# A change to a kernel

A Trainium2 kernel in raw Bass. Each change is traced through the code before it is run; then its result is given, and at the end why.

## The inputs

From the reference program:

~~~python
D_MODEL = 1024
BATCH = 1
SEQ = 256
DEPTH = 2
CHUNK = 64
Q_BLOCK = 128
N_A_LAYERS = DEPTH // 2
N_B_LAYERS = DEPTH - N_A_LAYERS
DIFF_HEAD_DIM = 64
DIFF_V_DIM = 2 * DIFF_HEAD_DIM
DIFF_HEADS = D_MODEL // DIFF_V_DIM
DIFF_WIDTH = DIFF_HEADS * DIFF_V_DIM
MLA_NOPE_DIM = 128
MLA_ROPE_DIM = 64
MLA_V_DIM = 128
MLA_HEADS = D_MODEL // MLA_V_DIM
MLA_Q_RANK = 384
MLA_KV_RANK = 256
ROPE_BASE = 10000.0
N_EXPERTS = 32
N_GROUPS = 8
TOP_K = 2
EXPERT_FF = 256
NORM_EPS = 1e-5
DEEPNORM_ALPHA = (2 * DEPTH) ** 0.25
DEEPNORM_BETA = (8 * DEPTH) ** -0.25
kernel_name = 'hybrid_diffattn_mla_moe_deepnorm'
_drawn_inputs = setup_inputs
def setup_inputs(seed: int = 0) -> dict:
    key = jax.random.key(seed)
    ks = jax.random.split(key, 19)
    d = D_MODEL
    def nrm(k, shape, scale):
        return jax.random.normal(k, shape, dtype=jnp.float32) * scale
    return {
        'x': nrm(ks[0], (BATCH, SEQ, d), 1.0),
        'diff_w_qkv': nrm(ks[1], (N_A_LAYERS, d, 3 * DIFF_WIDTH), d ** -0.5),
        'diff_lambda': nrm(ks[2], (N_A_LAYERS, 4, DIFF_HEAD_DIM), 0.1),
        'diff_subln_g': 1.0 + nrm(ks[3], (N_A_LAYERS, DIFF_V_DIM), 0.01),
        'diff_w_o': nrm(ks[4], (N_A_LAYERS, DIFF_WIDTH, d), DEEPNORM_BETA * DIFF_WIDTH ** -0.5),
        'mla_w_kv_a': nrm(ks[5], (d, MLA_KV_RANK + MLA_ROPE_DIM), d ** -0.5),
        'mla_kv_norm_g': 1.0 + nrm(ks[6], (MLA_KV_RANK,), 0.01),
        'mla_w_kv_b': nrm(ks[7], (MLA_KV_RANK, MLA_HEADS * (MLA_NOPE_DIM + MLA_V_DIM)), MLA_KV_RANK ** -0.5),
        'mla_w_q_a': nrm(ks[8], (N_B_LAYERS, d, MLA_Q_RANK), d ** -0.5),
        'mla_q_norm_g': 1.0 + nrm(ks[9], (N_B_LAYERS, MLA_Q_RANK), 0.01),
        'mla_w_q_b': nrm(ks[10], (N_B_LAYERS, MLA_Q_RANK, MLA_HEADS * (MLA_NOPE_DIM + MLA_ROPE_DIM)), MLA_Q_RANK ** -0.5),
        'mla_w_o': nrm(ks[11], (N_B_LAYERS, MLA_HEADS * MLA_V_DIM, d), DEEPNORM_BETA * (MLA_HEADS * MLA_V_DIM) ** -0.5),
        'router_w': nrm(ks[12], (d, N_EXPERTS), d ** -0.5),
        'router_b': nrm(ks[13], (N_EXPERTS,), 0.01),
        'moe_w_gate': nrm(ks[14], (DEPTH, N_EXPERTS, d, EXPERT_FF), d ** -0.5),
        'moe_w_up': nrm(ks[15], (DEPTH, N_EXPERTS, d, EXPERT_FF), d ** -0.5),
        'moe_w_down': nrm(ks[16], (DEPTH, N_EXPERTS, EXPERT_FF, d), DEEPNORM_BETA * EXPERT_FF ** -0.5),
        'ln_g': 1.0 + nrm(ks[17], (DEPTH, 2, d), 0.01),
        'ln_b': nrm(ks[18], (DEPTH, 2, d), 0.01),
    }
def setup_inputs(seed=0):
    import zlib
    import numpy as np
    out = dict(_drawn_inputs(seed))
    spreads = {}
    factors = {'diff_subln_g': 8.0, 'mla_kv_norm_g': 8.0, 'mla_q_norm_g': 8.0}
    for name, (base, spread) in spreads.items():
        noise = np.random.default_rng([zlib.crc32(name.encode()), seed]).standard_normal(out[name].shape)
        drawn = base * np.exp(spread * noise) if base else spread * noise
        out[name] = jnp.asarray(drawn.astype(out[name].dtype))
    for name, factor in factors.items():
        out[name] = (out[name] * factor).astype(out[name].dtype)
    return out
~~~

## The kernel

This version passes the check below. Parts that the changes do not touch are left out, as marked.

~~~python
import math
from contextlib import ExitStack
import numpy as np
import concourse.bass as bass
from concourse import mybir
F32 = mybir.dt.float32
F32R = mybir.dt.float32r
BF16 = mybir.dt.bfloat16
I32 = mybir.dt.int32
ALU = mybir.AluOpType
ACT = mybir.ActivationFunctionType
AX = mybir.AxisListType
P = 128
SEQ = 256
TT = SEQ // P
D = 1024
KD = D // P
# ... lines 18 to 20 left out
HEADS = 8
# ... lines 22 to 25 left out
EXPERTS, GROUPS, FF = 32, 8, 256
PER_GROUP = EXPERTS // GROUPS
WIN = 64
ROUNDS = SEQ // WIN
PAIRS = EXPERTS // 2
SLOTS = 3
# ... lines 32 to 37 stand in the diff
CONST = {}
_at = 0
for _name, _n in (("ident", P), ("ones", P), ("dist", 3 * P), ("mask", 3 * P), ("cos", TT * 32), ("sin", TT * 32),
                  ("ecol", ROUNDS * PAIRS), ("rowc", 1), ("w8", GROUPS), ("w32", EXPERTS), ("key", EXPERTS)):
# ... lines 42 to 44 left out
def shape_constants():
    c = np.zeros((P, CONSTS + P), np.float32)
    def put(name, a):
        lo, hi = CONST[name]
# ... lines 49 to 78 left out
        self.sems, self.totals, self.layer = sems, totals, layer
# ... lines 80 to 83 left out
def build(nc, consts, x, diff_w_qkv, diff_lambda, diff_subln_g, diff_w_o, mla_w_kv_a, mla_kv_norm_g, mla_w_kv_b,
          mla_w_q_a, mla_q_norm_g, mla_w_q_b, mla_w_o, router_w, router_b, moe_w_gate, moe_w_up, moe_w_down,
          ln_g, ln_b, out):
    with ExitStack() as ctx:
# ... lines 88 to 95 left out
        ring, ring_r = zip(*(sb_and_rounded(f"ring{s}", [P, SLOT]) for s in range(SLOTS)))
        xs = sb("x_res", [P, TT, D])
        xT, xT_r = sb_and_rounded("x_T", [P, KD, SEQ])
        work, work_r = sb_and_rounded("work", [P, 8192])
        scratch = sb("scratch", [P, 1920])
        cst = sb("cst", [P, CONSTS])
        tri_b = sb("tri_b", [P, P], BF16)
        ones_b = sb("ones_b", [P, P], BF16)
        zeros_b = sb("zeros_b", [P, 512], BF16)
# ... lines 105 to 118 left out
        offs = sb("window_offsets", [P, ROUNDS * EXPERTS + 2], I32)
        ident, ones = (cst[:, slice(*CONST[n])] for n in ("ident", "ones"))
        dist, mask = (cst[:, slice(*CONST[n])] for n in ("dist", "mask"))
        cos, sin = (cst[:, slice(*CONST[n])].rearrange("p (t f) -> p t f", t=TT) for n in ("cos", "sin"))
        ecol, rowc = (cst[:, slice(*CONST[n])] for n in ("ecol", "rowc"))
        w8, w32, ekey = (cst[:, slice(*CONST[n])] for n in ("w8", "w32", "key"))
        tri_f = work[:, 8064:8192]
        psum = ctx.enter_context(nc.psum_tensor("psum", [P, 8, 512], F32))
# ... lines 127 to 139 left out
        v = work[:, 6144:8192].rearrange("p (t n) -> p t n", t=TT)
        o_sb = qz[:, :, 0, :]
        o_sq = qz[:, :, 1, :]
# ... lines 143 to 150 stand in the diff
        kva = ring[1][:, 0:2560].rearrange("p (k n) -> p k n", k=KD)
        qa = ring[1][:, 2560:5632].rearrange("p (k n) -> p k n", k=KD)
        qb = ring[1][:, 5632:10240].rearrange("p (k n) -> p k n", k=QR // P)
        kvb = ring[2][:, 0:4096].rearrange("p (k n) -> p k n", k=KVR // P)
# ... lines 155 to 159 left out
        kr_raw = work[:, 7424:7552].rearrange("p (t n) -> p t n", t=TT)
        kr2 = work[:, 7552:7808].rearrange("p (t n) -> p t n", t=TT)
        sq_junk = work[:, 7808:8192]
        qr_raw = xT[:, 0:4, :].rearrange("p a b -> p (a b)").rearrange("p (t h d) -> p t h d", t=TT, h=HEADS)
        qr_rot = xT[:, 4:8, :].rearrange("p a b -> p (a b)").rearrange("p (t h d) -> p t h d", t=TT, h=HEADS)
        cqT = scratch[:, 0:768].rearrange("p (k t) -> p k t", k=QR // P)
        ckvT = scratch[:, 768:1280].rearrange("p (k t) -> p k t", k=KVR // P)
# ... lines 167 to 174 stand in the diff
        xsT = work[:, 0:KD * XW].rearrange("p (k s) -> p k s", k=KD)
        xg = work[:, KD * XW:KD * XW + SLOTS * KD * P].rearrange("p (b k c) -> p b k c", b=SLOTS, k=KD)
        top = work[:, KD * XW + 2 * KD * P:KD * XW + 3 * KD * P]
# ... lines 178 to 185 left out
        def xs_hi(t, k):
            part, first = (0, 0) if t == 0 else (1 + k // 4, 4 * (k // 4))
            return hi_parts[part][:, k - first, :]
        onehot_r = xT_r[:, 0:4, :].rearrange("p a b -> p (a b)").rearrange("p (t s) -> p t s", t=TT)
# ... lines 190 to 218 left out
        cast_ready, zeroed, lam_ready, lam_exp = (sem(n) for n in ("cast_ready", "zeroed", "lam_ready", "lam_exp"))
        totals = {"ps": 4, "sb": KD}
# ... lines 221 to 223 left out
        totals = {"sc_ps": 2 * HEADS, "sc_read": 2 * HEADS, "mx_ready": 2 * HEADS, "e_ready": 4 * HEADS,
                  "r_ready": HEADS, "e1_scaled": 2 * HEADS, "p_ready": 2 * HEADS, "pt_ps": HEADS, "pt_sb": HEADS,
                  "o_ps": HEADS, "o_sb": HEADS}
        sems = {n: sem(n) for n in totals}
        at = [Phase(sems, totals, l) for l in range(2)]
        sq_ready, ss_ready, sd_ready, rs_ready = sem("sq_ready"), sem("ss_ready"), sem("sd_ready"), sem("rs_ready")
        on_dve, on_pool, ot_ps, ot_sb = sem("on_dve"), sem("on_pool"), sem("ot_ps"), sem("ot_sb")
        o_lo_ready = sem("o_lo_ready")
        wo_ps = [sem(f"wo_ps{l}") for l in range(2)]
        totals = {"var": TT, "sd": TT, "rstd": TT, "norm": TT + 1, "x_dve": 1, "x_pool": 1}
# ... lines 234 to 242 stand in the diff
                  "ht_sb": PAIRS, "y_ps": PAIRS, "y_act": PAIRS, "y_dve": PAIRS, "g_part": 2 * PAIRS,
                  "g_ready": PAIRS, "c_ps": PAIRS, "sum_ps": 1}
        sems = {n: sem("moe_" + n) for n in totals}
        mo = [Phase(sems, totals, l) for l in range(2)]
# ... lines 247 to 253 left out
        dve_chain, act_chain, pool_chain = sem("dve_chain"), sem("act_chain"), sem("pool_chain")
# ... lines 255 to 266 left out
        def overflows(eng, l):
            eng.wait_ge(*mo[l]("offs_ready", 1))
            n = eng.value_load(offs[0:1, ROUNDS * EXPERTS:ROUNDS * EXPERTS + 1], min_val=0, max_val=SEQ)
            return n > WIN
        def routing():
            c, at_ = {}, 0
# ... lines 273 to 281 stand in the diff
            shape = [P, heads, 32]
            c = cos[:, t, :].unsqueeze(1).broadcast_to(shape)
            s = sin[:, t, :].unsqueeze(1).broadcast_to(shape)
            lo, hi = slice(0, 32), slice(32, 64)
            link(eng.tensor_tensor(dst[:, :, lo], src[:, :, lo], c, ALU.mult))
# ... lines 287 to 293 left out
        def _(sp):
# ... lines 295 to 389 left out
            sp.wait_ge(out_done, 16 * TT)
        @block.tensor
# ... lines 392 to 400 stand in the diff
                        last = pe.transpose(psum[:, 4 + k // 2, at_:at_ + P], xs[:, t, k::KD], ident)
                        if t and k % 2:
# ... lines 403 to 422 left out
            def diff_attention():
# ... lines 424 to 452 left out
                pe.wait_ge(zeroed, 2)
                def scores(h):
                    if h >= 2:
                        pe.wait_ge(*s("sc_read", 2 * (h - 1)))
                    for c in range(2):
                        bank = psum[:, 2 * (h % 2) + c, :]
                        mm(bank[:, 0:P], qz[:, h, c, 0:P], kT[:, h, 0:P], True, True)
                        mm(bank[:, P:3 * P], qz[:, h, c, P:SEQ], kT[:, h, :], True, True).then_inc(s["sc_ps"], 1)
                def transposes(h):
                    pe.wait_ge(*s("p_ready", 2 * (h + 1)))
# ... lines 463 to 469 stand in the diff
                    pe.wait_ge(*s("pt_sb", h + 1))
                    if h >= 2:
# ... lines 472 to 489 stand in the diff
                            last = pe.transpose(psum[:, 4 + b, a:a + P], o_sb[:, h, t * P:(t + 1) * P], ident)
                    last.then_inc(ot_ps, 1)
                pe.wait_ge(ot_sb, 4)
                out_projection(0, wo_a, o_lo_a)
            def mla_attention():
                transpose_x(2)
                pe.wait_ge(ld_qa, 16)
                for t in range(TT):
                    for k in range(KD):
                        last = mm(psum[:, 2 + t, 0:QR], xT[:, k, t * P:(t + 1) * P], qa[:, k, :], k == 0, k == KD - 1)
                    last.then_inc(mq["a_ps"], 1)
# ... lines 501 to 567 left out
                pe.wait_ge(mq["qt_sb"], 4)
                def scores(h):
                    if h >= 2:
                        pe.wait_ge(*s("sc_read", h - 1))
                    bank = psum[:, h % 2, :]
                    mm(bank[:, 0:P], qnT[:, h, 0:P], knT[:, h, 0:P], True, False)
                    mm(bank[:, 0:P], qrz[:, h, 0:P], krT2[:, 0:P], False, True)
                    mm(bank[:, P:3 * P], qnT[:, h, P:SEQ], knT[:, h, :], True, False)
                    mm(bank[:, P:3 * P], qrz[:, h, P:SEQ], krT2, False, True).then_inc(s["sc_ps"], 1)
                def transposes(h):
                    pe.wait_ge(*s("p_ready", 2 * (h + 1)))
# ... lines 579 to 585 stand in the diff
                    pe.wait_ge(*s("pt_sb", h + 1))
                    if h >= 2:
# ... lines 588 to 602 stand in the diff
                m = mo[l]
                transpose_x(2 * l + 1)
                pe.wait_ge(ld_rw[l], 16)
                for k in range(KD):
                    last = mm(psum[0:EXPERTS, 0, 0:SEQ], rw[:, k, :], xT[:, k, :], k == 0, k == KD - 1)
                last.then_inc(m["lgt_ps"], 1)
                pe.wait_ge(*m("lgt_sb", 1))
                for t in range(TT):
# ... lines 611 to 625 stand in the diff
                for k in range(KD):
                    for t in range(TT):
                        for half, part in enumerate((xs_hi(t, k), xs_lo[:, t, k, :])):
                            last = mm(psum[:, k, :], part, onehot_r[:, t, :],
                                      t == 0 and half == 0, t == TT - 1 and half == 1)
                    last.then_inc(m["sort_ps"], 1)
                pe.wait_ge(*m("diag_ready", 8))
                pe.wait_ge(*m("sort_act", 1))
                pe.wait_ge(*m("sort_dve", 1))
                for t in range(TT):
                    last = mm(psum[:, t, :], ones, diag[:, t, :, :].rearrange("p q n -> p (q n)"), True, True)
                last.then_inc(m["row_ps"], 1)
                pe.wait_ge(*m("sort_act", 4))
                pe.wait_ge(*m("sort_dve", 4))
# ... lines 640 to 726 left out
        def _(act):
            chain = Chain(act, act_chain)
# ... lines 729 to 747 left out
            def diff_attention():
# ... lines 749 to 781 left out
                nmx = small[:, 0:8].rearrange("p (b q c) -> p b q c", b=2, q=2)
                sums = small[:, 8:16].rearrange("p (b q c) -> p b q c", b=2, q=2)
                nlr = small[:, 24:28].rearrange("p (b q) -> p b q", b=2)
                part = (slice(0, P), slice(P, 3 * P))
                def exps(h):
# ... lines 787 to 814 stand in the diff
                    act.activation(oT[:, 2 * b:2 * b + 2, :], psum[:, 4 + b, :].rearrange("p (h t) -> p h t", h=2),
                                   ACT.Copy, scale=subg[:, :]).then_inc(x_hi_ready, 1)
            def mla_attention():
                act_xt(2)
                ss, sd = small[:, 0:4], small[:, 4:8]
                for i, (bank, n) in enumerate(((2, QR), (3, QR), (0, KVR), (1, KVR))):
                    act.wait_ge(mq["a_ps"], i + 1)
                    chain(act.activation(sq_junk[:, 0:n], psum[:, bank, 0:n], ACT.Square, accum_out=ss[:, i:i + 1]))
                    act.activation(sd[:, i:i + 1], ss[:, i:i + 1], ACT.Sqrt, scale=1.0 / n, bias=eps[:, :])\
                       .then_inc(mq["sd"], 1)
                act.wait_ge(mq["ct_ps"], 1)
# ... lines 826 to 832 left out
                for g in range(0, 12, 2):
# ... lines 834 to 838 left out
                    elif g < 8:
                        act.copy(knT[:, 2 * (g - 4):2 * (g - 4) + 2, :], src.rearrange("p (h t) -> p h t", h=2))\
                           .then_inc(mq["b_act"], 1)
                    else:
                        act.wait_ge(mq["krt_ps"], 1)
                        act.copy(v[:, (g - 8) // 2, 0:512], src).then_inc(mq["b_act"], 1)
                for b in range(2):
                    act.wait_ge(mq["qt_ps"], b + 1)
                    src = psum[0:ROPE, (7, 4)[b], :].rearrange("p (h t) -> p h t", h=2)
                    act.copy(qrz[0:ROPE, 4 * b:4 * b + 4:2, :], src).then_inc(mq["qt_sb"], 1)
                s = at[1]
                nmx = small[:, 16:20].rearrange("p (b q) -> p b q", b=2)
                sums = small[:, 20:24].rearrange("p (b q) -> p b q", b=2)
# ... lines 852 to 872 stand in the diff
                m = mo[l]
                act_xt(2 * l + 1)
                act.wait_ge(*m("lg_ps", 1))
                act.activation(routing()["score"], psum[:, 1, 0:64], ACT.Sigmoid).then_inc(m["score"], 1)
                for part, (t, k0, k1) in zip(hi_parts, hi_of):
                    act.wait_ge(*ln[2 * l](("x_dve", "x_pool")[t], 1))
                    act.copy(part, xs_tiles(t, k0, k1)).then_inc(m["hi_ready"], 1)
                for k in range(0, KD, 2):
                    act.wait_ge(*m("sort_ps", k + 1))
                    act.copy(xsT[:, k, 0:NSLOT], psum[:, k, :]).then_inc(m["sort_act"], 1)
                act.wait_ge(*m("row_ps", 1))
                for t in range(TT):
                    act.copy(gate_row[:, :, t * P:(t + 1) * P],
                             psum[:, t, 2 * P:4 * P].rearrange("p (j n) -> p j n", j=2)).then_inc(m["row_sb_a"], 1)
                def pair(i, s, first=False):
# ... lines 888 to 894 left out
                    act.copy(hT, psum[:, 7, 0:FF].rearrange("p (k c) -> p k c", k=2)).then_inc(m["ht_sb"], 1)
# ... lines 896 to 931 left out
        def _(dve):
            chain = Chain(dve, dve_chain)
# ... lines 934 to 945 left out
            def layer_norm(n, ready):
                def add(t):
# ... lines 948 to 986 left out
            def diff_attention():
# ... lines 988 to 1020 left out
                chain(dve.tensor_scalar(nlam[:, :], nlam[:, :], LAMBDA_INIT, None, ALU.subtract))
                chain(dve.tensor_scalar(subg[:, :], subg[:, :], 1.0 - LAMBDA_INIT, None, ALU.mult))
                s = at[0]
                nmx = small[:, 0:8].rearrange("p (b q c) -> p b q c", b=2, q=2)
                sums = small[:, 8:16].rearrange("p (b q c) -> p b q c", b=2, q=2)
# ... lines 1026 to 1042 stand in the diff
                    chain(dve.reciprocal(rec[:, h % 2, :, :], sums[:, h % 2, :, :]))
                    dve.tensor_scalar(nlr[:, h % 2, :], rec[:, h % 2, :, 1], nlam[:, :], None, ALU.mult)\
# ... lines 1045 to 1081 stand in the diff
                                             .rearrange("p (h t) -> p h t", h=2), scalar=subg[:, :],
                                             in1=oT[:, 2 * b:2 * b + 2, :], op0=ALU.mult, op1=ALU.subtract)\
                       .then_inc(ot_sb, 1)
                wo_lower(0, wo_a)
            def mla_attention():
# ... lines 1087 to 1089 left out
                sd, rstd = small[:, 4:8], small[:, 8:12]
                for i, (bank, n) in enumerate(((2, QR), (3, QR), (0, KVR), (1, KVR))):
                    dve.wait_ge(mq["sd"], i + 1)
# ... lines 1093 to 1099 left out
                dve.tensor_scalar(cqT[:, 2, :], psum[:, 5, 0:SEQ], qg[:, 2:3], None, ALU.mult).then_inc(mq["ct_sb"], 1)
# ... lines 1101 to 1107 left out
                dve.tensor_copy(kr2[:, :, ROPE:2 * ROPE], kr2[:, :, 0:ROPE]).then_inc(mq["kr_rot"], 1)
                banks = [4, 5, 0, 1, 6, 7, 4, 5, 0, 1, 2, 3]
                for g in range(1, 12, 2):
# ... lines 1111 to 1122 left out
                    else:
                        dve.wait_ge(mq["krt_ps"], 1)
                        dve.wait_ge(mq["qr_rot_pool"], 1)
                        dve.tensor_copy(v[:, (g - 8) // 2, 512:1024], src).then_inc(mq["b_dve"], 1)
                dve.wait_ge(mq["krt_ps"], 1)
                dve.tensor_copy(krT2, psum[:, 6, 0:SEQ]).then_inc(mq["krt_sb"], 1)
                for b in range(2):
                    dve.wait_ge(mq["qt_ps"], b + 1)
                    src = psum[ROPE:P, (7, 4)[b], :].rearrange("p (h t) -> p h t", h=2)
                    dve.tensor_copy(qrz[ROPE:P, 4 * b + 1:4 * b + 4:2, :], src).then_inc(mq["qt_sb"], 1)
                s = at[1]
                nmx = small[:, 16:20].rearrange("p (b q) -> p b q", b=2)
# ... lines 1135 to 1154 stand in the diff
                    dve.tensor_tensor(o_lo_b[:, h, :], psum[:, 4 + h % 2, 0:SEQ], oT[:, h, :], ALU.subtract)\
# ... lines 1156 to 1167 stand in the diff
                m = mo[l]
                dve_xt(2 * l + 1)
                dve.wait_ge(*xt[2 * l + 1]("ps", 4))
                scale_shift(2 * l)
                dve.wait_ge(*m("lgt_ps", 1))
                dve.tensor_copy(logit_T, psum[0:EXPERTS, 0, 0:SEQ]).then_inc(m["lgt_sb"], 1)
                c = routing()
                both = TT * EXPERTS
                def tt(dst, a, b, op):
                    chain(dve.tensor_tensor(dst, a, b, op))
                def te(a):
                    return a.rearrange("p (t e) -> p t e", t=TT)
                def spread(a, n):
                    return a.unsqueeze(2).broadcast_to([P, TT, n])
                def per_tile(a, n):
                    return a.unsqueeze(1).broadcast_to([P, TT, n])
# ... lines 1184 to 1214 left out
                dve.tensor_tensor(c["chosen"], oh[:, 0], oh[:, 1], ALU.add).then_inc(m["m_ready"], 1)
                kg = small[:, 0:8].rearrange("p (q t) -> p q t", q=4)
                slot = small[:, 8:12].rearrange("p (j t) -> p j t", j=2)
                total = small[:, 12:14]
                prod = c["prod"].rearrange("p (j n) -> p j n", j=2)
                oh2 = c["oh"].rearrange("p (j n) -> p j n", j=2)
                def pick(dst, src):
# ... lines 1222 to 1258 stand in the diff
                dve.wait_ge(*m("row_ps", 1))
                dve.wait_ge(*m("row_sb_a", TT))
                for t in range(TT):
                    dve.tensor_scalar(key_row[:, :, t * P:(t + 1) * P],
                                      psum[:, t, 0:2 * P].rearrange("p (j n) -> p j n", j=2), rowc, None,
                                      ALU.subtract).then_inc(m["row_sb_d"], 1)
                dve.wait_ge(*m("row_sb_d", TT))
                def weights(i, r, buf, part, ready, n):
                    at_ = ecol[:, bass.ds(i + r * PAIRS, 1)]
                    dve.scalar_tensor_tensor(out=comb[:, buf, :], in0=key_row[:, 0, :], scalar=at_,
                                             in1=gate_row[:, 0, :], op0=ALU.is_equal, op1=ALU.mult).then_inc(part, 1)
                    dve.scalar_tensor_tensor(out=g_tmp, in0=key_row[:, 1, :], scalar=at_,
                                             in1=gate_row[:, 1, :], op0=ALU.is_equal, op1=ALU.mult).then_inc(part, 1)
# ... lines 1272 to 1309 left out
        def _(pool):
            chain = Chain(pool, pool_chain)
# ... lines 1312 to 1329 left out
            def moe(l):
# ... lines 1331 to 1341 left out
                kg = small[:, 0:8].rearrange("p (q t) -> p q t", q=4)
# ... lines 1343 to 1357 left out
                with pool.If(overflows(pool, l)):
# ... lines 1359 to 1363 left out
                    pool.wait_ge(ov[l]["xg"], 2 * PAIRS * (ROUNDS - 1))
            pool.memset(qz[DH:P, :, 0, :], 0.0).then_inc(zeroed, 1)
            pool.memset(qz[0:DH, :, 1, :], 0.0).then_inc(zeroed, 1)
# ... lines 1367 to 1378 stand in the diff
            pool.wait_ge(*mo[0]("xg_ready", 2 * PAIRS))
            pool.memset(qrz[ROPE:P, 0::2, :], 0.0).then_inc(mq["zeroed"], 1)
            pool.wait_ge(mq["zeroed"], 1)
            pool.memset(qrz[0:ROPE, 1::2, :], 0.0).then_inc(mq["zeroed"], 1)
            pool.wait_ge(mq["zeroed"], 2)
            layer_norm(1)
            pool.wait_ge(mq["qr_raw"], 2)
            rotate(pool, chain, qr_rot[:, 1, :, :], qr_raw[:, 1, :, :], 1, rope_tmp2, HEADS)\
                .then_inc(mq["qr_rot_pool"], 1)
            pool.wait_ge(mq["b_ps"], 4)
# ... lines 1389 to 1409 left out
~~~

## The check

Each version is built for the chip and then run in the instruction-level simulator with its race detector on. The run must end, and the outputs must be finite and agree with the reference within bounds. A version can fail by a data race, a semaphore race, a deadlock, NaN or inf, wrong values, a read of memory that it has not written, or a refusal by the build. The simulator fills memory that was never written with NaN and refuses most reads of bytes that still belong to an earlier tile.

## Change 1, to the kernel above

~~~diff
--- before.py
+++ after.py
@@ -32,6 +32,7 @@
 KEY = 1024
 NSLOT = 2 * SEQ
 BIG = 1e30
+NORM_WAIT, TOP_WAIT, SORT_WAIT = (8, 4), 20, 8
 GU = KD * FF
 DN = (FF // P) * D
 SLOT = 4 * GU + 2 * DN
@@ -143,8 +144,10 @@
         oT = xT_r
         o_lo_a = work_r[:, 0:4096].rearrange("p (h c t) -> p h c t", h=HEADS, c=2)[:, :, 1, :]
         o_lo_b = work_r[:, 0:2048].rearrange("p (h t) -> p h t", h=HEADS)
-        lg = scratch[:, 0:1536].rearrange("p (b c n) -> p b c n", b=2, c=2)
-        aT = scratch[:, 1536:1920]
+        x_flat = xT.rearrange("p k t -> p (k t)")
+        lg = [a.rearrange("p (c n) -> p c n", c=2) for a in (
+            scratch[:, 0:768], scratch[:, 768:1536], x_flat[:, 0:768], x_flat[:, 768:1536])]
+        aT = [scratch[:, 1536:1920], x_flat[:, 1536:1920]]
         lam_in = scratch[:, 0:256].rearrange("p (i d) -> p i d", i=4)
         lam_prod = scratch[:, 256:384].rearrange("p (i d) -> p i d", i=2)
         lam_dot = small[:, 28:30]
@@ -167,8 +170,8 @@
         krT2 = scratch[:, 1280:1536]
         rope_tmp = scratch[:, 1536:1792].rearrange("p (h d) -> p h d", h=HEADS)
         rope_tmp2 = sq_junk[:, 0:256].rearrange("p (h d) -> p h d", h=HEADS)
-        mlg = scratch[:, 0:768].rearrange("p (b n) -> p b n", b=2)
-        pT = scratch[:, 768:1152]
+        mlg = [scratch[:, 0:384], scratch[:, 384:768], scratch[:, 1536:1920]]
+        pT = [scratch[:, 768:1152], ring[2][:, 0:384]]
         gb = [a.rearrange("p (s n) -> p s n", s=2) for a in (
             work[:, 4096:6144], ring[1][:, 10240:SLOT], work[:, 4096:6144], work[:, 0:2048])]
         XW = NSLOT + WIN
@@ -234,9 +237,9 @@
         sems = {n: sem("ln_" + n) for n in totals}
         ln = [Phase(sems, totals, n) for n in range(4)]
         mq = {n: sem("mla_" + n) for n in (
-            "a_ps", "sq", "sd", "rstd", "c_ready", "kr_raw", "kr_rot", "ct_ps", "ct_sb", "qr_ps", "qr_raw", "qr_rot_dve",
-            "qr_rot_pool", "b_ps", "b_sb", "b_act", "b_dve", "qt_ps", "qt_sb", "krt_ps", "krt_sb", "zeroed")}
-        totals = {"lgt_ps": 1, "lgt_sb": 1, "lg_ps": 1, "score": 1, "m_ready": 1, "rank_ps": 1, "offs_ready": 1,
+            "a_ps", "sd", "rstd", "c_ready", "kr_rot", "ct_ps", "ct_sb", "qr_ps", "qr_raw", "qr_rot_dve",
+            "qr_rot_pool", "b_ps", "b_act", "b_dve", "qt_ps", "qt_sb", "krt_ps", "krt_sb", "zeroed")}
+        totals = {"lgt_ps": 1, "lgt_sb": 1, "lg_ps": 1, "score": 1, "m_ready": 1, "cnt_ps": 1, "cnt_sb": 1, "rank_ps": 1, "offs_ready": 1,
                   "iota_ready": 1, "hi_ready": 3, "lo_ready": 3, "hot_ready": TT, "pad_zero": 1, "key_ready": 1, "sort_ps": KD, "sort_act": KD // 2,
                   "sort_dve": KD // 2, "diag_ready": 4 * TT, "row_ps": 1, "row_sb_a": TT, "row_sb_d": TT,
                   "xg_ready": 2 * PAIRS, "gu_ps": PAIRS, "s_ready": PAIRS, "h_ready": PAIRS, "ht_ps": PAIRS,
@@ -273,9 +276,10 @@
             for name, n in (("score", 64), ("sel", 64), ("mx2", 32), ("mn2", 32), ("t1", 16), ("t2", 16), ("t3", 16),
                             ("gs", 16), ("gmax", 2), ("gkey", 16), ("gmask", 16), ("masked", 64), ("m1", 2),
                             ("e1", 64), ("k1", 2), ("oh", 128), ("prod", 128), ("cnt", 32), ("pre", 64),
-                            ("rank", 64), ("start", 64), ("s12", 4), ("chosen", 32)):
+                            ("rank", 64), ("chosen", 32), ("cnt_col", 64)):
                 c[name] = top[:, at_:at_ + n]
                 at_ += n
+            c["cnt_col"] = c["cnt_col"].bitcast(BF16)[0:EXPERTS, :]
             c["chosen"] = c["chosen"].bitcast(BF16).rearrange("p (t e) -> p t e", t=TT)
             return c
         def rotate(eng, link, dst, src, t, tmp, heads):
@@ -392,9 +396,13 @@
         def _(pe):
             def mm(dst, lhsT, rhs, start, stop):
                 return pe.matmul(dst, lhsT, rhs, start=start, stop=stop, skip_group_check=True)
+            def keep_clock(n, bank=4):
+                for _ in range(n):
+                    mm(psum[:, bank, :], zeros_b[:, 0:P], zeros_b[:, :], True, True)
             def transpose_x(n):
                 for t in range(TT):
                     if n:
+                        keep_clock(NORM_WAIT[t], (4, 0)[t])
                         pe.wait_ge(*ln[n - 1]("norm", (1, 3)[t]))
                     for k in range(KD):
                         at_ = (k % 2) * SEQ + t * P
@@ -463,7 +471,7 @@
                     if h >= 2:
                         pe.wait_ge(*s("pt_sb", h - 1))
                     for b in range(3):
-                        last = pe.transpose(psum[:, 4 + h % 2, b * P:(b + 1) * P], lg[:, h % 2, 0, b * P:(b + 1) * P],
+                        last = pe.transpose(psum[:, 4 + h % 2, b * P:(b + 1) * P], lg[h % 4][:, 0, b * P:(b + 1) * P],
                                             ident)
                     last.then_inc(s["pt_ps"], 1)
                 def values(h):
@@ -472,18 +480,23 @@
                         pe.wait_ge(*s("o_sb", h - 1))
                     bank = psum[:, 6 + h % 2, :]
                     hv = slice(h * P, (h + 1) * P)
-                    mm(bank[:, 0:P], aT[:, 0:P], v[:, 0, hv], True, True)
-                    mm(bank[:, P:SEQ], aT[:, P:2 * P], v[:, 0, hv], True, False)
-                    mm(bank[:, P:SEQ], aT[:, 2 * P:3 * P], v[:, 1, hv], False, True).then_inc(s["o_ps"], 1)
-                scores(0)
-                scores(1)
+                    a = aT[h % 2]
+                    mm(bank[:, 0:P], a[:, 0:P], v[:, 0, hv], True, True)
+                    mm(bank[:, P:SEQ], a[:, P:2 * P], v[:, 0, hv], True, False)
+                    mm(bank[:, P:SEQ], a[:, 2 * P:3 * P], v[:, 1, hv], False, True).then_inc(s["o_ps"], 1)
+                for h in range(3):
+                    scores(h)
                 for h in range(HEADS):
+                    if h + 3 < HEADS:
+                        scores(h + 3)
                     transposes(h)
-                    if h + 2 < HEADS:
-                        scores(h + 2)
-                    values(h)
+                    if h >= 1:
+                        values(h - 1)
+                values(HEADS - 1)
                 for b in range(4):
-                    pe.wait_ge((on_dve, on_pool)[b // 2], 1)
+                    pe.wait_ge(on_dve, min(b + 1, 2))
+                    if b >= 2:
+                        pe.wait_ge(on_pool, 1)
                     for h in (2 * b, 2 * b + 1):
                         for t in range(TT):
                             a = (h % 2) * SEQ + t * P
@@ -579,7 +592,7 @@
                     if h >= 2:
                         pe.wait_ge(*s("pt_sb", h - 1))
                     for b in range(3):
-                        last = pe.transpose(psum[:, 2 + h % 2, b * P:(b + 1) * P], mlg[:, h % 2, b * P:(b + 1) * P],
+                        last = pe.transpose(psum[:, 2 + h % 2, b * P:(b + 1) * P], mlg[h % 3][:, b * P:(b + 1) * P],
                                             ident)
                     last.then_inc(s["pt_ps"], 1)
                 def values(h):
@@ -588,15 +601,17 @@
                         pe.wait_ge(o_lo_ready, h - 1)
                     bank = psum[:, 4 + h % 2, :]
                     hv = slice(h * P, (h + 1) * P)
-                    mm(bank[:, 0:SEQ], v[:, 0, hv], pT[:, 0:SEQ], True, False)
-                    mm(bank[:, P:SEQ], v[:, 1, hv], pT[:, SEQ:3 * P], False, True).then_inc(s["o_ps"], 1)
-                scores(0)
-                scores(1)
+                    mm(bank[:, 0:SEQ], v[:, 0, hv], pT[h % 2][:, 0:SEQ], True, False)
+                    mm(bank[:, P:SEQ], v[:, 1, hv], pT[h % 2][:, SEQ:3 * P], False, True).then_inc(s["o_ps"], 1)
+                for h in range(3):
+                    scores(h)
                 for h in range(HEADS):
+                    if h + 3 < HEADS:
+                        scores(h + 3)
                     transposes(h)
-                    if h + 2 < HEADS:
-                        scores(h + 2)
-                    values(h)
+                    if h >= 1:
+                        values(h - 1)
+                values(HEADS - 1)
                 pe.wait_ge(o_lo_ready, HEADS)
                 out_projection(1, wo_b, o_lo_b)
             def moe(l):
@@ -611,15 +626,27 @@
                     last = pe.transpose(psum[:, 1, t * EXPERTS:(t + 1) * EXPERTS], logit_T[:, t * P:(t + 1) * P],
                                         ident[0:EXPERTS, 0:EXPERTS])
                 last.then_inc(m["lg_ps"], 1)
+                pe.wait_ge(cast_ready, 3)
+                keep_clock(TOP_WAIT)
                 pe.wait_ge(*m("m_ready", 1))
-                pe.wait_ge(cast_ready, 3)
                 chosen = routing()["chosen"]
+                count = psum[0:EXPERTS, 3, 0:P]
+                for t in range(TT):
+                    last = mm(count, chosen[:, t, :], ones_b[:, :], t == 0, t == TT - 1)
+                last.then_inc(m["cnt_ps"], 1)
                 rank = psum[:, 2, :]
-                mm(rank[:, 0:32], tri_b[:, :], chosen[:, 0, :], True, True)
-                mm(rank[:, 32:64], tri_b[:, :], chosen[:, 1, :], True, False)
-                mm(rank[:, 32:64], ones_b[:, :], chosen[:, 0, :], False, True)
-                mm(rank[:, 64:96], ones_b[:, :], chosen[:, 0, :], True, False)
-                mm(rank[:, 64:96], ones_b[:, :], chosen[:, 1, :], False, True).then_inc(m["rank_ps"], 1)
+                for at_ in (0, 64):
+                    mm(rank[:, at_:at_ + 32], tri_b[:, :], chosen[:, 0, :], True, at_ == 0)
+                    mm(rank[:, at_ + 32:at_ + 64], tri_b[:, :], chosen[:, 1, :], True, False)
+                    mm(rank[:, at_ + 32:at_ + 64], ones_b[:, :], chosen[:, 0, :], False, at_ == 0)
+                mm(rank[:, 128:160], ones_b[:, :], chosen[:, 0, :], True, False)
+                mm(rank[:, 128:160], ones_b[:, :], chosen[:, 1, :], False, True)
+                pe.wait_ge(*m("cnt_sb", 1))
+                count, before = routing()["cnt_col"], tri_b[0:EXPERTS, 0:EXPERTS]
+                mm(rank[:, 64:96], count, before, False, True)
+                mm(rank[:, 96:128], count, before, False, True)
+                mm(rank[:, 160:192], count, before, True, True).then_inc(m["rank_ps"], 1)
+                keep_clock(SORT_WAIT)
                 pe.wait_ge(*m("hi_ready", 3))
                 pe.wait_ge(*m("lo_ready", 3))
                 pe.wait_ge(*m("hot_ready", TT))
@@ -787,28 +814,38 @@
                     act.wait_ge(*s("mx_ready", 2 * (h + 1)))
                     for c in range(2):
                         for q in range(2):
-                            e = lg[:, h % 2, c, part[q]]
+                            e = lg[h % 4][:, c, part[q]]
                             act.activation(e, e, ACT.Exp, bias=nmx[:, h % 2, q, c:c + 1],
                                            accum_out=sums[:, h % 2, q, c:c + 1]).then_inc(s["e_ready"], 1)
                 def scale_second(h):
                     act.wait_ge(*s("r_ready", h + 1))
                     for q in range(2):
-                        e = lg[:, h % 2, 1, part[q]]
+                        e = lg[h % 4][:, 1, part[q]]
                         act.activation(e, e, ACT.Copy, scale=nlr[:, h % 2, q:q + 1]).then_inc(s["e1_scaled"], 1)
                 def out(h):
                     act.wait_ge(*s("o_ps", h + 1))
                     act.copy(o_sb[:, h, :], psum[:, 6 + h % 2, 0:SEQ]).then_inc(s["o_sb"], 1)
+                def transposed(h):
+                    act.wait_ge(*s("pt_ps", h + 1))
+                    if h >= 2:
+                        act.wait_ge(*s("o_ps", h - 1))
+                    act.copy(aT[h % 2], psum[:, 4 + h % 2, 0:3 * P]).then_inc(s["pt_sb"], 1)
                 exps(0)
+                exps(1)
                 for h in range(HEADS):
                     scale_second(h)
-                    if h + 1 < HEADS:
-                        exps(h + 1)
                     if h >= 1:
-                        out(h - 1)
+                        transposed(h - 1)
+                    if h >= 2:
+                        out(h - 2)
+                    if h + 2 < HEADS:
+                        exps(h + 2)
+                transposed(HEADS - 1)
+                out(HEADS - 2)
                 out(HEADS - 1)
                 wo_upper(wo_a, ld_wo_a)
                 ss, sd = small[:, 32:48], small[:, 48:64]
-                act.wait_ge(ss_ready, 1)
+                act.wait_ge(ss_ready, 2)
                 act.activation(sd, ss, ACT.Sqrt, scale=1.0 / P, bias=eps[:, :]).then_inc(sd_ready, 1)
                 for b in range(4):
                     act.wait_ge(ot_ps, b + 1)
@@ -852,21 +889,28 @@
                 def exps(h):
                     act.wait_ge(*s("mx_ready", 2 * (h + 1)))
                     for q, part in enumerate((slice(0, P), slice(P, 3 * P))):
-                        e = mlg[:, h % 2, part]
+                        e = mlg[h % 3][:, part]
                         act.activation(e, e, ACT.Exp, bias=nmx[:, h % 2, q:q + 1],
                                        accum_out=sums[:, h % 2, q:q + 1]).then_inc(s["e_ready"], 1)
                 def out(h):
                     act.wait_ge(*s("o_ps", h + 1))
                     act.copy(oT[:, h, :], psum[:, 4 + h % 2, 0:SEQ]).then_inc(s["o_sb"], 1)
+                def transposed(h):
+                    act.wait_ge(*s("pt_ps", h + 1))
+                    if h >= 2:
+                        act.wait_ge(*s("o_ps", h - 1))
+                    act.copy(pT[h % 2], psum[:, 2 + h % 2, 0:3 * P]).then_inc(s["pt_sb"], 1)
                 exps(0)
+                exps(1)
                 for h in range(HEADS):
-                    if h + 1 < HEADS:
-                        exps(h + 1)
-                    act.wait_ge(*s("pt_ps", h + 1))
                     if h >= 1:
-                        act.wait_ge(*s("o_ps", h))
-                        out(h - 1)
-                    act.copy(pT, psum[:, 2 + h % 2, 0:3 * P]).then_inc(s["pt_sb"], 1)
+                        transposed(h - 1)
+                    if h >= 2:
+                        out(h - 2)
+                    if h + 2 < HEADS:
+                        exps(h + 2)
+                transposed(HEADS - 1)
+                out(HEADS - 2)
                 out(HEADS - 1)
                 wo_upper(wo_b, ld_wo_b)
             def moe(l):
@@ -1026,17 +1070,18 @@
                 rec = small[:, 16:24].rearrange("p (b q c) -> p b q c", b=2, q=2)
                 nlr = small[:, 24:28].rearrange("p (b q) -> p b q", b=2)
                 def logits(h):
-                    if h >= 2:
-                        dve.wait_ge(*s("pt_ps", h - 1))
+                    if h >= 4:
+                        dve.wait_ge(*s("pt_ps", h - 3))
+                    b = lg[h % 4]
                     for c in range(2):
                         dve.wait_ge(*s("sc_ps", 2 * h + c + 1))
-                        dve.scalar_tensor_tensor(out=lg[:, h % 2, c, :], in0=dist, scalar=-(2.0 ** -(h + 1)),
+                        dve.scalar_tensor_tensor(out=b[:, c, :], in0=dist, scalar=-(2.0 ** -(h + 1)),
                                                  in1=psum[:, 2 * (h % 2) + c, 0:3 * P], op0=ALU.mult, op1=ALU.add)\
                            .then_inc(s["sc_read"], 1)
                     dve.wait_ge(*s("sc_read", 2 * (h + 1)))
-                    dve.tensor_reduce(nmx[:, h % 2, 0, :], lg[:, h % 2, :, 0:P], AX.X, ALU.max, negate=True)\
+                    dve.tensor_reduce(nmx[:, h % 2, 0, :], b[:, :, 0:P], AX.X, ALU.max, negate=True)\
                        .then_inc(s["mx_ready"], 1)
-                    dve.tensor_reduce(nmx[:, h % 2, 1, :], lg[:, h % 2, :, P:3 * P], AX.X, ALU.max, negate=True)\
+                    dve.tensor_reduce(nmx[:, h % 2, 1, :], b[:, :, P:3 * P], AX.X, ALU.max, negate=True)\
                        .then_inc(s["mx_ready"], 1)
                 def reciprocals(h):
                     dve.wait_ge(*s("e_ready", 4 * (h + 1)))
@@ -1045,37 +1090,32 @@
                        .then_inc(s["r_ready"], 1)
                 def probabilities(h):
                     dve.wait_ge(*s("e1_scaled", 2 * (h + 1)))
+                    e = lg[h % 4]
                     for q, part in enumerate((slice(0, P), slice(P, 3 * P))):
-                        dve.scalar_tensor_tensor(out=lg[:, h % 2, 0, part], in0=lg[:, h % 2, 0, part],
-                                                 scalar=rec[:, h % 2, q, 0:1], in1=lg[:, h % 2, 1, part],
-                                                 op0=ALU.mult, op1=ALU.add).then_inc(s["p_ready"], 1)
-                def transposed(h):
-                    dve.wait_ge(*s("pt_ps", h + 1))
-                    if h >= 1:
-                        dve.wait_ge(*s("o_ps", h))
-                    dve.tensor_copy(aT, psum[:, 4 + h % 2, 0:3 * P]).then_inc(s["pt_sb"], 1)
+                        dve.scalar_tensor_tensor(out=e[:, 0, part], in0=e[:, 0, part], scalar=rec[:, h % 2, q, 0:1],
+                                                 in1=e[:, 1, part], op0=ALU.mult, op1=ALU.add)\
+                           .then_inc(s["p_ready"], 1)
                 logits(0)
+                logits(1)
                 for h in range(HEADS):
-                    if h + 1 < HEADS:
-                        logits(h + 1)
                     reciprocals(h)
-                    if h >= 1:
-                        transposed(h - 1)
+                    if h + 2 < HEADS:
+                        logits(h + 2)
                     probabilities(h)
-                transposed(HEADS - 1)
                 ss, sd = small[:, 32:48], small[:, 48:64]
-                dve.wait_ge(*s("o_sb", HEADS))
-                chain(dve.tensor_tensor(o_sq[:, 0:4, :], o_sb[:, 0:4, :], o_sb[:, 0:4, :], ALU.mult))
-                dve.wait_ge(sq_ready, 1)
-                dve.tensor_reduce(ss, o_sq.rearrange("p h (q d) -> p h q d", q=2), AX.X, ALU.add)\
-                   .then_inc(ss_ready, 1)
+                for heads, n in (((0, 6), 6), ((6, 8), 8)):
+                    dve.wait_ge(sq_ready, n)
+                    dve.tensor_reduce(ss[:, 2 * heads[0]:2 * heads[1]],
+                                      o_sq[:, heads[0]:heads[1], :].rearrange("p h (q d) -> p h q d", q=2), AX.X, ALU.add)\
+                       .then_inc(ss_ready, 1)
                 dve.wait_ge(sd_ready, 1)
                 rs = small[:, 32:48].rearrange("p (h q) -> p h q", h=HEADS)
                 dve.reciprocal(small[:, 32:48], sd).then_inc(rs_ready, 1)
                 dve.wait_ge(rs_ready, 1)
-                o4 = o_sb[:, 0:4, :].rearrange("p h (q d) -> p h q d", q=2)
-                dve.tensor_tensor(o4, o4, rs[:, 0:4, :].unsqueeze(3).broadcast_to([P, 4, 2, P]), ALU.mult)\
-                   .then_inc(on_dve, 1)
+                for lo, hi in ((0, 2), (2, 5)):
+                    o4 = o_sb[:, lo:hi, :].rearrange("p h (q d) -> p h q d", q=2)
+                    dve.tensor_tensor(o4, o4, rs[:, lo:hi, :].unsqueeze(3).broadcast_to([P, hi - lo, 2, P]), ALU.mult)\
+                       .then_inc(on_dve, 1)
                 for b in range(4):
                     dve.wait_ge(x_hi_ready, 4 + b + 1)
                     dve.scalar_tensor_tensor(out=o_lo_a[:, 2 * b:2 * b + 2, :], in0=psum[:, 4 + b, :]
@@ -1135,20 +1175,21 @@
                 sums = small[:, 20:24].rearrange("p (b q) -> p b q", b=2)
                 rec = small[:, 24:28].rearrange("p (b q) -> p b q", b=2)
                 def logits(h):
-                    if h >= 2:
-                        dve.wait_ge(*s("pt_ps", h - 1))
+                    if h >= 3:
+                        dve.wait_ge(*s("pt_ps", h - 2))
                     dve.wait_ge(*s("sc_ps", h + 1))
-                    dve.tensor_tensor(mlg[:, h % 2, :], psum[:, h % 2, 0:3 * P], mask, ALU.add)\
-                       .then_inc(s["sc_read"], 1)
+                    dve.tensor_tensor(mlg[h % 3], psum[:, h % 2, 0:3 * P], mask, ALU.add).then_inc(s["sc_read"], 1)
                     dve.wait_ge(*s("sc_read", h + 1))
                     for q, part in enumerate((slice(0, P), slice(P, 3 * P))):
-                        dve.tensor_reduce(nmx[:, h % 2, q:q + 1], mlg[:, h % 2, part], AX.X, ALU.max, negate=True)\
+                        dve.tensor_reduce(nmx[:, h % 2, q:q + 1], mlg[h % 3][:, part], AX.X, ALU.max, negate=True)\
                            .then_inc(s["mx_ready"], 1)
+                def reciprocals(h):
+                    dve.wait_ge(*s("e_ready", 2 * (h + 1)))
+                    dve.reciprocal(rec[:, h % 2, :], sums[:, h % 2, :]).then_inc(s["r_ready"], 1)
                 def probabilities(h):
-                    dve.wait_ge(*s("e_ready", 2 * (h + 1)))
-                    chain(dve.reciprocal(rec[:, h % 2, :], sums[:, h % 2, :]))
+                    dve.wait_ge(*s("r_ready", h + 1))
                     for q, part in enumerate((slice(0, P), slice(P, 3 * P))):
-                        dve.tensor_scalar(mlg[:, h % 2, part], mlg[:, h % 2, part], rec[:, h % 2, q:q + 1], None,
+                        dve.tensor_scalar(mlg[h % 3][:, part], mlg[h % 3][:, part], rec[:, h % 2, q:q + 1], None,
                                           ALU.mult).then_inc(s["p_ready"], 1)
                 def o_lower(h):
                     dve.wait_ge(*s("o_sb", h + 1))
@@ -1156,12 +1197,15 @@
                        .then_inc(o_lo_ready, 1)
                 dve.wait_ge(mq["b_ps"], 12)
                 logits(0)
+                logits(1)
                 for h in range(HEADS):
-                    if h + 1 < HEADS:
-                        logits(h + 1)
+                    reciprocals(h)
+                    if h >= 2:
+                        o_lower(h - 2)
+                    if h + 2 < HEADS:
+                        logits(h + 2)
                     probabilities(h)
-                    if h >= 1:
-                        o_lower(h - 1)
+                o_lower(HEADS - 2)
                 o_lower(HEADS - 1)
                 wo_lower(1, wo_b)
             def moe(l):
@@ -1222,37 +1266,29 @@
                     tt(prod, oh2, src.unsqueeze(1).broadcast_to([P, 2, both]), ALU.mult)
                     chain(dve.tensor_reduce(dst, c["prod"].rearrange("p (j t e) -> p j t e", j=2, t=TT), AX.X, ALU.add))
                 pick(kg[:, 2:4, :], c["score"])
+                dve.wait_ge(*m("cnt_ps", 1))
+                dve.tensor_copy(c["cnt_col"], psum[0:EXPERTS, 3, 0:P]).then_inc(m["cnt_sb"], 1)
                 tt(total, kg[:, 2, :], kg[:, 3, :], ALU.add)
                 chain(dve.reciprocal(total, total))
                 tt(kg[:, 2:4, :], kg[:, 2:4, :], total.unsqueeze(1).broadcast_to([P, 2, TT]), ALU.mult)
                 dve.wait_ge(*m("rank_ps", 1))
-                pre = [c["pre"][:, 0:32], c["pre"][:, 32:64]]
-                chain(dve.memset(pre[0][:, 0:1], 0.0))
-                chain(dve.tensor_copy(pre[0][:, 1:32], psum[:, 2, 64:95]))
-                for n, d in enumerate((1, 2, 4, 8, 16)):
-                    a, b = pre[n % 2], pre[(n + 1) % 2]
-                    chain(dve.tensor_copy(b[:, 0:d], a[:, 0:d]))
-                    tt(b[:, d:], a[:, d:], a[:, 0:32 - d], ALU.add)
-                start = pre[1]
-                for r in range(ROUNDS):
-                    chain(dve.tensor_scalar(offs[:, r * EXPERTS:(r + 1) * EXPERTS], start, float(WIN * r), float(NSLOT),
-                                            ALU.add, ALU.min))
-                chain(dve.tensor_reduce(c["cnt"][:, 0:1], psum[:, 2, 64:96], AX.X, ALU.max))
-                dve.tensor_copy(offs[:, ROUNDS * EXPERTS:ROUNDS * EXPERTS + 1], c["cnt"][:, 0:1])\
-                   .then_inc(m["offs_ready"], 1)
-                rank = psum[:, 2, 0:both]
-                tt(te(c["start"]), te(rank), per_tile(start, EXPERTS), ALU.add)
-                pick(slot, c["start"])
-                tt(te(c["rank"]), te(rank), per_tile(ekey, EXPERTS), ALU.add)
-                tt(prod, oh2, c["rank"].unsqueeze(1).broadcast_to([P, 2, both]), ALU.mult)
-                dve.tensor_reduce(kg[:, 0:2, :], c["prod"].rearrange("p (j t e) -> p j t e", j=2, t=TT), AX.X, ALU.add)\
-                   .then_inc(m["key_ready"], 1)
+                pick(slot, psum[:, 2, both:2 * both])
                 dve.wait_ge(*m("iota_ready", 1))
                 for t in range(TT):
                     chain(dve.tensor_scalar(onehot_r[:, t, :], iota, slot[:, 0, t:t + 1], None, ALU.is_equal))
                     dve.scalar_tensor_tensor(out=onehot_r[:, t, :], in0=iota, scalar=slot[:, 1, t:t + 1],
                                              in1=onehot_r[:, t, :], op0=ALU.is_equal, op1=ALU.add)\
                        .then_inc(m["hot_ready"], 1)
+                tt(te(c["rank"]), te(psum[:, 2, 0:both]), per_tile(ekey, EXPERTS), ALU.add)
+                tt(prod, oh2, c["rank"].unsqueeze(1).broadcast_to([P, 2, both]), ALU.mult)
+                dve.tensor_reduce(kg[:, 0:2, :], c["prod"].rearrange("p (j t e) -> p j t e", j=2, t=TT), AX.X, ALU.add)\
+                   .then_inc(m["key_ready"], 1)
+                for r in range(ROUNDS):
+                    chain(dve.tensor_scalar(offs[:, r * EXPERTS:(r + 1) * EXPERTS], psum[:, 2, 160:192], float(WIN * r),
+                                            float(NSLOT), ALU.add, ALU.min))
+                chain(dve.tensor_reduce(c["cnt"][:, 0:1], psum[:, 2, 128:160], AX.X, ALU.max))
+                dve.tensor_copy(offs[:, ROUNDS * EXPERTS:ROUNDS * EXPERTS + 1], c["cnt"][:, 0:1])\
+                   .then_inc(m["offs_ready"], 1)
                 for k in range(1, KD, 2):
                     dve.wait_ge(*m("sort_ps", k + 1))
                     dve.tensor_copy(xsT[:, k, 0:NSLOT], psum[:, k, :]).then_inc(m["sort_dve"], 1)
@@ -1367,12 +1403,13 @@
             pool.wait_ge(zeroed, 2)
             pool.wait_ge(qkv_ps, 12)
             split_wo(0, wo_a, ld_wo_a)
-            pool.wait_ge(*at[0]("o_sb", HEADS))
-            pool.tensor_tensor(o_sq[:, 4:8, :], o_sb[:, 4:8, :], o_sb[:, 4:8, :], ALU.mult).then_inc(sq_ready, 1)
+            for h in range(HEADS):
+                pool.wait_ge(*at[0]("o_sb", h + 1))
+                pool.tensor_tensor(o_sq[:, h, :], o_sb[:, h, :], o_sb[:, h, :], ALU.mult).then_inc(sq_ready, 1)
             pool.wait_ge(rs_ready, 1)
             rs = small[:, 32:48].rearrange("p (h q) -> p h q", h=HEADS)
-            o4 = o_sb[:, 4:8, :].rearrange("p h (q d) -> p h q d", q=2)
-            pool.tensor_tensor(o4, o4, rs[:, 4:8, :].unsqueeze(3).broadcast_to([P, 4, 2, P]), ALU.mult)\
+            o4 = o_sb[:, 5:8, :].rearrange("p h (q d) -> p h q d", q=2)
+            pool.tensor_tensor(o4, o4, rs[:, 5:8, :].unsqueeze(3).broadcast_to([P, 3, 2, P]), ALU.mult)\
                 .then_inc(on_pool, 1)
             layer_norm(0)
             moe(0)
~~~

### Trace

1. The diff, in order.
- Constants `NORM_WAIT`, `TOP_WAIT` and `SORT_WAIT`.
- `lg` becomes four buffers (two in `scratch`, two in `x_flat` over xT) and `aT` two.
- `mlg` becomes three buffers; `pT` two, one in `ring[2][:, 0:384]`.
- Semaphores: `sq`, `kr_raw`, `b_sb` leave; `cnt_ps`, `cnt_sb` enter.
- `routing()`: `start`, `s12` leave; `cnt_col` enters.
- PE: `keep_clock` on banks 4 and 0; both attentions look three scores ahead and delay `values`; `on_dve` waits split; count matmuls in bank 3; rank groups in bank 2 rebuilt.
- ACT: takes over `transposed`; waits `ss_ready` 2.
- DVE: logits two ahead; reduction in 6+2 heads; scaling 2+3 heads; MLA reciprocal on `r_ready`; router tail reordered with onehot before key and offsets.
- Pool: squares per head; scales heads 5 to 7.

2. Can four `lg` buffers be overwritten early? `logits(4)` writes `lg[0]` after `pt_ps` 1, so `transposes(0)` is done. `logits(7)` waits `pt_ps` 4, so `transposes(3)` is done. `lg[2]` sits on xT, which QKV read; `logits(2)` waits `sc_ps` 5, and PE matmuls complete in program order, so the QKV reads are over.

3. Statistics with two buffers. `logits(2)` overwrites nmx[0] after `reciprocals(0)` waited `e_ready` 4, so `exps(0)` has read it. `reciprocals(2)` overwrites nlr[0] after `probabilities(0)` waited `e1_scaled` 2. In MLA, `exps(h+2)` overwrites sums[h%2] after `mx_ready` from `logits(h+2)`, which follows `reciprocals(h)` on the strict FIFO of VectorE. These hold.

4. Does the differential attention deadlock? At h=0 PE does `scores(3)`, needing `sc_read` 4 from the prologue's `logits(1)`. Middle, h=3: ACT does `scale_second(3)`, then `transposed(2)` on `pt_ps` 3 and `o_ps` 1, `out(1)` on `o_ps` 2, and `exps(5)` on `logits(5)`. DVE's `logits(5)` needs `pt_ps` 2 and `scores(5)`, which PE issued at h=2. Last: `values(7)` needs `pt_sb` 8 from `transposed(7)`, which needs `pt_ps` 8 and `o_ps` 6. Every wait points backwards.

5. Does MLA deadlock? DVE at h=2 does `o_lower(0)`, needing `out(0)`, which ACT reaches at h=2 after `transposed(1)`; that needs `pt_ps` 2 and so `probabilities(1)`, already done. `logits(4)` needs `pt_ps` 2. No cycle shows. `r_ready` advances 8 in layer 0, matching its total, so layer 1's base is right.

6. `pT[1]` lies on kvb, whose matmuls precede on PE. Whether an expert load reaches ring[2] meanwhile depends on left-out SP lines; nothing rests on that here.

7. Squares: Pool writes `o_sq[:, h]` after `o_sb` h+1. That follows `values(h)`, issued after `scores(h)`, so PE no longer reads qz for that head. DVE waits `sq_ready` 6 then 8; ss columns 0:12 and 12:16 cover all 16. PE b=2 reads heads 4 and 5 and waits `on_dve` 2 plus `on_pool` 1. Complete.

8. `keep_clock` reads zeros_b in `transpose_x(1)` before the printed `cast_ready` wait. The cast lines are left out. tri_f lies on v's bytes, so at least that cast precedes attention. The other casts and the banks of `out_projection` are unseen, so this stays undecided.

9. Router names: the widths add to 934 of the 1024 columns in `top`. `cnt_col` is 64 fp32 words, hence 128 bf16, on 32 partitions. The DVE copy from bank 3 is legal, and PE waits `cnt_sb` before sort reaches bank 3.

10. Rank groups in bank 2. `mm(rank[:, 64:96], tri_b..., True, False)` opens columns 64:96. Then `mm(rank[:, 96:128], tri_b..., True, False)` and `mm(rank[:, 128:160], ..., True, False)` start in the same bank. Does the later `mm(rank[:, 64:96], count, before, False, True)` still add? The Trainium skill's PSUM page says a first matmul clears the bits of the whole 2 KiB bank on the quadrants it writes, not only its columns. After the start at 128:160, the bits of 64:128 are clear, and the following matmul without start touches 128:160 only. So the count matmuls at 64:96 and 96:128 overwrite: the rank is lost and only the expert's start remains. `pick(slot, psum[:, 2, both:2 * both])` then gives every token of one expert the same slot, and the onehot sums several rows into it. That is finite and wrong. `skip_group_check=True` leaves the simulator silent about it.

11. Bank 2 again, later. The old DVE order read rank for offsets and keys before raising `hot_ready`. Now, after the last `hot_ready` increment, DVE still reads bank 2: `te(psum[:, 2, 0:both])`, four `tensor_scalar` of `psum[:, 2, 160:192]`, and `tensor_reduce` of `psum[:, 2, 128:160]`.

12. What holds PE back? After `rank_ps` and `keep_clock(SORT_WAIT)` on bank 4, it waits `hi_ready` 3, `lo_ready` 3 and `hot_ready` TT, then loops `mm(psum[:, k, :], part, onehot_r...)`. At k=2, after eight matmuls for k=0 and 1, it writes all 512 columns of bank 2. The next waits, `diag_ready` and `sort_act`, stand after the loop. `key_ready` and `offs_ready` are not waited on here. `hi_ready` comes from ACT copies of xs, which do not depend on the DVE tail. Could `lo_ready` carry an order? DVE's stretch from `hot_ready` to `sort_dve` is printed whole and raises no `lo_ready`; the code behind `lo_ready` is left out, but a split of xs has no need of keys or offsets.

13. So PE writes and DVE reads of bank 2 are unordered, overlap in bytes and share a bank. Besides the race, offsets could be read as sorted activations. The PSUM page calls two engines on one bank and quadrant a collision.

14. Ranking: the attention rewrite closes. Layer 0's router has two faults: lost ranks from step 10, visible only in the output comparison, and the bank 2 race from step 12, which the race detector would meet during the run whatever the timing. The forecast is a data race first, with wrong values behind it.

Verdict before the run: it fails with a data race (chance of passing: 4 in 100).

### Result

The version failed with a data race.

~~~text
PsumBankConflict: PSUM bank conflict (core 0): PE WRITE(psum) and the earlier DVE READ(psum) both use PSUM bank 2, partitions 0-31, and nothing orders them: the earlier instruction is DVE instruction #183 and engine PE is only synchronized with DVE instructions through #182.
Prior Instruction I-3378 : DVE TensorTensor out=[dt.float32@work_set+7430:[[8192, 128], [1, 64]]] in=[dt.float32@psum_set+1024:[[4096, 128], [1, 64]], dt.float32@cst_set+1257:[[1289, 128], [0, 2], [1, 32]]] op=AluOpType.add  update:S[dve_chain]++1
Current Instruction I-1313 :  PE Matmult out=[dt.float32@psum_set+1024:[[4096, 128], [1, 512]]] in=[dt.float32r@x_T_rounded_52_set:[[2048, 128], [1, 512]], dt.float32r@x_T_rounded_52_set+1280:[[2048, 128], [1, 128]]] start_tensor_calc=True stop_tensor_calc=False tile_size=(128, 128) tile_position=(0, 0) 
~~~

## Trying a fix

Steps 12 and 13 name this race: the DVE add is the key sum over `psum[:, 2, 0:both]` (DVE #183), the PE matmul the k=2 sort write. PE needs `offs_ready` at k=2. Step 10's early starts in bank 2 are mended too, each group closing before another opens.

~~~diff
--- before.py
+++ after.py
@@ -636,13 +636,15 @@
                 last.then_inc(m["cnt_ps"], 1)
                 rank = psum[:, 2, :]
-                for at_ in (0, 64):
-                    mm(rank[:, at_:at_ + 32], tri_b[:, :], chosen[:, 0, :], True, at_ == 0)
-                    mm(rank[:, at_ + 32:at_ + 64], tri_b[:, :], chosen[:, 1, :], True, False)
-                    mm(rank[:, at_ + 32:at_ + 64], ones_b[:, :], chosen[:, 0, :], False, at_ == 0)
+                mm(rank[:, 0:32], tri_b[:, :], chosen[:, 0, :], True, True)
+                mm(rank[:, 32:64], tri_b[:, :], chosen[:, 1, :], True, False)
+                mm(rank[:, 32:64], ones_b[:, :], chosen[:, 0, :], False, True)
                 mm(rank[:, 128:160], ones_b[:, :], chosen[:, 0, :], True, False)
                 mm(rank[:, 128:160], ones_b[:, :], chosen[:, 1, :], False, True)
                 pe.wait_ge(*m("cnt_sb", 1))
                 count, before = routing()["cnt_col"], tri_b[0:EXPERTS, 0:EXPERTS]
+                mm(rank[:, 64:96], tri_b[:, :], chosen[:, 0, :], True, False)
                 mm(rank[:, 64:96], count, before, False, True)
+                mm(rank[:, 96:128], tri_b[:, :], chosen[:, 1, :], True, False)
+                mm(rank[:, 96:128], ones_b[:, :], chosen[:, 0, :], False, False)
                 mm(rank[:, 96:128], count, before, False, True)
                 mm(rank[:, 160:192], count, before, True, True).then_inc(m["rank_ps"], 1)
@@ -652,4 +654,6 @@
                 pe.wait_ge(*m("hot_ready", TT))
                 for k in range(KD):
+                    if k == 2:
+                        pe.wait_ge(*m("offs_ready", 1))
                     for t in range(TT):
                         for half, part in enumerate((xs_hi(t, k), xs_lo[:, t, k, :])):
~~~

`offs_ready` is raised after every DVE read of bank 2, and DVE needs nothing from the sort to reach it, so the wait orders the banks without a cycle. The rank groups keep their sums and add no matmul. What remains is what the race hid: `keep_clock` on banks 4 and 0 before later transposes, and `pT[1]` in `ring[2]`, where left-out loads may land. Those unseen lines hold the chance down. Chance of passing: 66 in 100.

The patched version passed the check.

The pass confirms that waiting on `offs_ready` at k = 2 orders bank 2 without a deadlock, and that neither suspected risk fails the check; it was not run on a chip. The wait cures the race. It gives up overlap of the sort from k = 2 on with the key and offset work. Raising `hot_ready` after those reads would also order them, but undoes the reordering. The rank hunk was not tested alone, so no run shows its need.

## Why change 1 failed

The rule is that accesses by two engines to one PSUM bank and quadrant must be ordered; here PE may write bank 2 only after a wait that covers the last DVE read of the rank results in it. In the earlier kernel every read of rank stood before the `hot_ready` increments, so that wait covered bank 2.

The Trainium skill's PSUM page says a TensorE write against a VectorE read in one bank and quadrant raises `PSUM_COLLISION` and returns mostly wrong data. A chip is therefore harmed when the two overlap.

The trace in hindsight. The forecast of a data race was right. Steps 11 to 13 decided it, and they hold. The result settles step 12's doubt: no left-out `lo_ready` line orders PE behind the read. Steps 6 and 8 left the ring[2] load and the zeros_b read open on left-out lines; the patched version leaves both uses as they were and passes, so the check finds no fault in either. Step 10's second fault follows from the PSUM page, but no run reached an output with it in place. The patched version lacks it: each of 64:96 and 96:128 now starts after `cnt_sb` and takes its count matmul before the next start.

To carry over. When reads of a PSUM bank are moved after a semaphore increment, check whether that increment was what held back another engine's next access to that bank in the same quadrant. When groups share a bank and a quadrant, check that no start falls between a group's start and its last accumulating matmul.
